# A change to a kernel

A Trainium2 kernel in raw Bass. Each change is traced through the code before it is run; then its result is given, and at the end why.

## The inputs

From the reference program:

~~~python
D_MODEL = 2048
BATCH = 1
SEQ = 256
DEPTH = 1
D_INNER_A = 3 * D_MODEL // 2
HEAD_DIM_A = 64
N_HEADS_A = D_INNER_A // HEAD_DIM_A
N_GROUPS_A = 8
HEADS_PER_GROUP = N_HEADS_A // N_GROUPS_A
D_STATE_A = 128
CONV_A = 4
CHUNK = 256
CONV_DIM_A = D_INNER_A + 2 * N_GROUPS_A * D_STATE_A
D_S5 = D_MODEL // 2
S5_GROUP = 16
N_GROUPS_S5 = D_S5 // S5_GROUP
S5_STATE = 64
D_FF = 256 * ((8 * D_MODEL // 3 + 255) // 256)
CONV_FFN = 3
EPS = 1e-6
DT_MIN = 1e-3
DT_MAX = 1e-1
EIG_MAX = -1e-4
IN_COLS = D_INNER_A + CONV_DIM_A + N_HEADS_A + D_S5 + 2 * D_MODEL
kernel_name = "hybrid_ssd_s5_gated_convffn"
~~~

The reference program's inputs, by name, type and shape:

~~~text
x: float32 [1, 256, 2048]
norm_mix_w: float32 [1, 2048]
w_in: float32 [1, 2048, 13360]
conv_a_w: float32 [1, 4, 5120]
conv_a_b: float32 [1, 5120]
dt_bias: float32 [1, 48]
a_log: float32 [1, 48]
d_a: float32 [1, 48]
norm_a_w: float32 [1, 3072]
w_proj_a: float32 [1, 3072, 2048]
s5_lam_re: float32 [1, 64, 64]
s5_lam_im: float32 [1, 64, 64]
s5_log_dt: float32 [1, 64]
s5_b_re: float32 [1, 64, 64, 16]
s5_b_im: float32 [1, 64, 64, 16]
s5_c_re: float32 [1, 64, 16, 64]
s5_c_im: float32 [1, 64, 16, 64]
s5_d: float32 [1, 1024]
w_s5_glu: float32 [1, 1024, 4096]
w_out: float32 [1, 2048, 2048]
norm_ffn_w: float32 [1, 2048]
w_up: float32 [1, 2048, 11264]
conv_ffn_w: float32 [1, 3, 11264]
conv_ffn_b: float32 [1, 11264]
w_down: float32 [1, 5632, 2048]
norm_final_w: float32 [2048]
~~~

## The kernel

This version passes the check below. Parts that the changes do not touch are left out, as marked.

~~~python
import math
from contextlib import ExitStack
import numpy as np
import concourse.bass as bass
from concourse import mybir
F32, F32R, I32 = mybir.dt.float32, mybir.dt.float32r, mybir.dt.int32
ALU, ACTF = mybir.AluOpType, mybir.ActivationFunctionType
ds = bass.ds
P = 128
L = 256
D_MODEL, D_INNER, D_S5, D_FF = 2048, 3072, 1024, 5632
HEADS, GROUPS = 48, 8
# ... lines 13 to 16 left out
KT = D_MODEL // P
S5T = 32
RING = 4
# ... lines 20 to 23 left out
UNIT0, GROUP0, N_UNITS, N_ALL = {}, {}, 0, 0
for _n, (_g, _q, _b) in PHASES.items():
    UNIT0[_n], GROUP0[_n] = N_UNITS, N_ALL
    N_UNITS, N_ALL = N_UNITS + _g * _q, N_ALL + _g
# ... lines 28 to 36 left out
TWO_PI = 6.2831850
class Tally:
    def __init__(self, eng, sem):
        self.eng, self.sem, self.n, self.i, self.per, self.start = eng, sem, 0, None, 0, 0
    def enter(self, i, per, first=0):
        self.i, self.per, self.first, self.start = i, per, first, self.n
    def leave(self, turns):
        assert self.n - self.start == self.per, f"{self.n - self.start} steps in a turn, not {self.per}"
        self.i, self.n = None, self.start + (turns - self.first) * self.per
# ... lines 46 to 51 left out
    def done(self, ins):
        self.begun(ins)
        self.hold()
def build_program(nc, a, out):
    ctx = ExitStack()
    with ctx:
        base = nc.sbuf_base + -nc.sbuf_base % 64
        room = nc.sbuf_usable_end - base
        K = 1024
# ... lines 61 to 67 left out
        act16 = at("act16", [P, KT, 2 * L], F32R, 48 * K)
        zx = at("zx", [P, 24, 2, L], F32, 80 * K)
# ... lines 70 to 73 left out
        gates = at("gates", [P, 32, L], F32, 128 * K)
        bc = at("bc", [P, GROUPS, 2, L], F32, 152 * K)
        xin = at("xin", [P, KT, L], F32, 152 * K)
        ub = at("ub", [P, 8, L], F32, 168 * K)
        h = at("h", [P, KT, L], F32, 168 * K)
        yb_hl = at("yb_hl", [P, 8, 2 * L], F32R, 181 * K)
# ... lines 80 to 92 left out
        s5p = at("s5p", [P, 21, S5T], F32, 120 * K)
# ... lines 94 to 96 left out
        W = 176 * K
# ... lines 98 to 104 left out
        dtt = at("dtt", [P, 2, HEADS], F32, W + 20480)
        dtw = at("dtw", [P, 7, L], F32, W)
        C = W + 21 * K
        hw = at("hw", [P, 2, L], F32, 189 * K)
        hsum = at("hsum", [P, 2, L], F32, C)
        tsum = at("tsum", [P, 2, L], F32, C + 2048)
# ... lines 111 to 114 left out
        rs = at("rs", [P, L], F32, C + 8832)
# ... lines 116 to 118 left out
        s5k = at("s5k", [P, 2, S5T], F32, C + 10368)
        dtp = at("dtp", [P, 3], F32, C + 10624)
        scr = nc.dram_tensor("decay_rows", (HEADS, L), F32).ap()
        psum = ctx.enter_context(nc.psum_tensor("psum", [P, 8, 512], F32))
# ... lines 123 to 127 left out
        DTT = psum[:, 5, 0:2 * HEADS].rearrange("p (s h) -> p s h", s=2)
# ... lines 129 to 133 left out
        hi_ready, lo_ready, unit_used, hsum_ready, sum_ready = map(
            sem, ("hi_ready", "lo_ready", "unit_used", "hsum_ready", "sum_ready"))
        dve_step, act_step, pool_step, const_ready = map(sem, ("dve_step", "act_step", "pool_step", "const_ready"))
        s5_square, s5_inv, dtp_in = sem("s5_square"), sem("s5_inv"), sem("dtp_in")
        xsq_used, xw_ready, xwhi_ready, xwlo_ready, u_ready, s5p_ready, hw_ready, hwhi_ready, hwlo_ready = map(
            sem, ("xsq_used", "xw_ready", "xwhi_ready", "xwlo_ready", "u_ready", "s5p_ready", "hw_ready", "hwhi_ready",
                  "hwlo_ready"))
        xsq_ready, sq_ready, sqacc_ready, ns_ready, rs_ready, v_ready, vhi_ready, vlo_ready = map(
            sem, ("xsq_ready", "sq_ready", "sqacc_ready", "ns_ready", "rs_ready", "v_ready", "vhi_ready", "vlo_ready"))
        dt_in, dt_exp, dt_row, dt_T, dt_v = map(sem, ("dt_in", "dt_exp", "dt_row", "dt_T", "dt_v"))
        iota_ready, angm_ready, tap_ready = map(sem, ("iota_ready", "angm_ready", "tap_ready"))
        th_ready, sincos, bu_ready, ang_ready, tab_ready, x5_ready, y5_ready, cz_ready, y5_out, y5_gelu, y5_hi, y5_lo = map(
            sem, ("th_ready", "sincos", "bu_ready", "ang_ready", "tab_ready", "x5_ready", "y5_ready", "cz_ready",
                  "y5_out", "y5_gelu", "y5_hi", "y5_lo"))
# ... lines 148 to 150 left out
        yz_ready, ysq_ready, yns_ready, yrs_ready, yv_ready, yhi_ready, ylo_ready = map(
            sem, ("yz_ready", "ysq_ready", "yns_ready", "yrs_ready", "yv_ready", "yhi_ready", "ylo_ready"))
        ga_sig, gb_sig, glu_sig, m_sum, m_hi, m_lo, conv2_done, silu2_done, f_sum, f_hi, f_lo = map(
            sem, ("ga_sig", "gb_sig", "glu_sig", "m_sum", "m_hi", "m_lo", "conv2_done", "silu2_done", "f_sum",
                  "f_hi", "f_lo"))
# ... lines 156 to 162 left out
        def _(sp):
# ... lines 164 to 186 left out
        def _(pool):
# ... lines 188 to 219 left out
            def horner(to, x, coefs):
                step.done(G.tensor_scalar(to, x, coefs[0], None, ALU.mult))
                for c in coefs[1:]:
                    both(to, to, c, x, ALU.add, ALU.mult)
            def mul(to, x, y, op=ALU.mult):
                step.done(G.tensor_tensor(to, x, y, op))
# ... lines 226 to 294 left out
            for n in range(2):
# ... lines 296 to 298 left out
                with pool.Fori(0, 8) as i:
                    pool.wait_ge(sqacc_ready, i + (9 * n + 1))
                    pool.wait_ge(sq_ready, i + (8 * n + 1))
                    nc.gpsimd.tensor_tensor(sqacc[:, :, :], sqacc[:, :, :], sq[:, :, :],
                                            ALU.add).then_inc(sqacc_ready, 1)
        @block.scalar
        def _(act):
            step = Tally(act, act_step)
            fn = nc.scalar.activation
            def split_hi(n, ahead=0):
                s = n % RING
                act.wait_ge(w_in[s], ahead * (16 // RING) + 16 * (n // RING + 1))
                if n >= RING:
                    act.wait_ge(unit_used, ahead + (n - RING + 1))
                fn(whi[:, s, :], raw[:, s, :], ACTF.Copy).then_inc(hi_ready, 1)
            def take_hsum(g, end, gi=0, ui=0):
                act.wait_ge(unit_used, ui + end)
                if g:
                    act.wait_ge(sum_ready, gi + g)
                tiles = slice(0, 2 if g else 1)
                fn(hsum[:, tiles, :], sums(g, 1)[:, tiles, :], ACTF.Copy).then_inc(hsum_ready, 1)
            def root(count, to):
                step.done(fn(rs[:, :], NS, ACTF.Ln, bias=EPS, scale=1.0 / count))
                fn(rs[:, :], rs[:, :], ACTF.Exp, scale=-0.5).then_inc(to, 1)
            def phase(name):
                groups, quads, per = PHASES[name]
                return groups // per, per, quads, UNIT0[name], GROUP0[name]
            def squares(c):
# ... lines 327 to 329 left out
                fn(xsq[:, c % 2], xin[:, 4 * c:4 * c + 4, :], ACTF.Square).then_inc(xsq_ready, 1)
            def weighed_hi(c):
                act.wait_ge(xw_ready, c + 1)
                fn(nw[:, 4 * c:4 * c + 4, 0:L], xin[:, 4 * c:4 * c + 4, :], ACTF.Copy).then_inc(xwhi_ready, 1)
# ... lines 334 to 338 left out
            squares(3)
            weighed_hi(2)
            split_hi(0)
# ... lines 342 to 370 stand in the diff
                step.done(fn(ang[:, 1, :], iota[:, :], ACTF.Identity, scale=f, bias=0.25))
                fn(angm[:, :, :], ang[:, :, :], ACTF.Identity, bias=MAGIC).then_inc(angm_ready, 1)
# ... lines 373 to 384 stand in the diff
                for t in range(2):
                    if name == "zx":
                        to, q = zx[:, ds(i * 4 + (r - 1 + t), 1), 1, :], i * 4 + (r - 1 + t)
                    else:
                        to, q = bc[:, ds(i * 4 + r, 1), t, :], i * 8 + (24 + 2 * r + t)
                    ins = fn(to.rearrange("p o n -> p (o n)"), cpad[:, t, 3:3 + L], ACTF.Identity,
                             scale=col("conv_a_w", q * 4 + 3), bias=col("conv_a_b", q))
# ... lines 392 to 397 stand in the diff
                    fn(to, to, ACTF.Silu).then_inc(z_done, 1)
                elif name == "zx":
                    act.wait_ge(conv_done, i * 2 + (r // 2 + 1))
                    act.nop(nofuse=True)
                    to = zx[:, ds(i * 4 + (r - 1), 2), 1, :]
                    fn(to, to, ACTF.Silu).then_inc(xbc_done, 1)
                else:
                    act.wait_ge(conv_done, i * per + (12 + r + 1))
                    to = bc[:, ds(i * 4 + r, 1), :, :].rearrange("p o c n -> p (o c) n")
# ... lines 407 to 439 stand in the diff
                step.leave(6)
            mixer_turn("bc", 0, 6, ("zx", 5, 3))
            mixer_turn("bc", 1, 7, ("bc", 0, 3))
            def group_root(g):
                act.wait_ge(yns_ready, g + 1)
                root(TPG * P, yrs_ready)
            def group_hi(g):
                act.wait_ge(yv_ready, g + 1)
                fn(y_hl[:, ds(g * TPG, TPG), 0:L], zx[:, ds(g * TPG, TPG), 1, :], ACTF.Copy).then_inc(yhi_ready, 1)
            def gate_turn(i, prev):
                _, per, quads, u0, g0 = phase("gate")
                def hi(j):
                    split_hi(u0 + j + RING, i * 8)
                def decay(half):
                    act.wait_ge(scan_ready, i * 2 + (half + 1))
                    fn(dec[half][:, :, :], dec[half][:, :, :], ACTF.Exp).then_inc(exp_ready, 1)
# ... lines 456 to 460 left out
                fn(bst[:, :], bc[:, ds(i, 1), 0, :].rearrange("p o n -> p (o n)"), ACTF.Copy).then_inc(staged, 1)
                fn(xst[:, :, :], zx[:, ds(i * TPG, TPG), 1, :], ACTF.Copy).then_inc(staged, 1)
# ... lines 463 to 484 left out
                fn(zx[:, ds(i * TPG, TPG), 0, :], zx[:, ds(i * TPG, TPG), 1, :], ACTF.Square).then_inc(ysq_ready, 1)
                take_hsum(g0 + 1, u0 + 8, i * 2, i * 8)
            gate_turn(0, None)
            with act.Fori(1, GROUPS) as i:
# ... lines 489 to 510 stand in the diff
            def merged_hi(g):
                act.wait_ge(m_sum, g + 1)
                fn(act16[:, ds(g, 1), 0:L], gates[:, ds(g, 1), :], ACTF.Copy).then_inc(m_hi, 1)
            def glu_turn(i, r, prev):
                _, per, quads, u0, g0 = phase("glu")
                to = gates[:, ds(i * 2 + (16 + r), 1), :]
                fn(to, to, ACTF.Sigmoid).then_inc(gb_sig, 1)
# ... lines 518 to 531 left out
            def weighed_h_hi(g):
                act.wait_ge(hw_ready, g + 1)
                act.nop(nofuse=True)
                fn(nw[:, ds(g * 2, 2), 0:L], hw[:, :, :], ACTF.Copy).then_inc(hwhi_ready, 1)
            def residual_phase(name, n, i, r, prev=None, last=False):
# ... lines 537 to 544 left out
                act.wait_ge(sum_ready, i * per + (g0 + r + 1))
                act.wait_ge(sqacc_ready, i * per + (9 * n + r + 1))
                fn(sq[:, :, :], h[:, ds(i * (2 * per) + 2 * r, 2), :], ACTF.Square).then_inc(sq_ready, 1)
# ... lines 548 to 559 left out
            def up_turn(i, r, prev, skip=0):
                _, per, quads, u0, g0 = phase("up")
# ... lines 562 to 589 left out
        def _(dve):
            step = Tally(dve, dve_step)
            V = nc.vector
            def split_lo(n, ahead=0):
                s = n % RING
                dve.wait_ge(hi_ready, ahead + (n + 1))
                V.tensor_tensor(wlo[:, s, :], raw[:, s, :], whi[:, s, :], ALU.subtract).then_inc(lo_ready, 1)
            def add_halves(to, g, gi=0):
                dve.wait_ge(hsum_ready, gi + (g + 1))
                tiles = slice(0, 2 if g else 1)
                V.tensor_tensor(to, sums(g, 0)[:, tiles, :], hsum[:, tiles, :], ALU.add).then_inc(sum_ready, 1)
            def wide_rs(n):
                return rs[:, :].rearrange("p (o n) -> p o n", o=1).to_broadcast([P, n, L])
            def horner(to, x, coefs):
                step.done(V.tensor_scalar(to, x, coefs[0], None, ALU.mult))
                for c in coefs[1:]:
                    step.done(V.scalar_tensor_tensor(to, to, c, x, ALU.add, ALU.mult))
            def mul(to, x, y, op=ALU.mult):
                step.done(V.tensor_tensor(to, x, y, op))
# ... lines 609 to 613 left out
            def weighed_lo(c):
                dve.wait_ge(xwhi_ready, c + 1)
                k = slice(4 * c, 4 * c + 4)
                V.tensor_tensor(nw[:, k, L:2 * L], xin[:, k, :], nw[:, k, 0:L], ALU.subtract).then_inc(xwlo_ready, 1)
# ... lines 618 to 625 left out
            split_lo(0)
            weighed_lo(3)
            for n in range(1, RING):
                split_lo(n)
# ... lines 630 to 677 stand in the diff
                V.scalar_tensor_tensor(ang[:, :, :], angm[:, :, :], MAGIC, ang[:, :, :], ALU.subtract,
                                       ALU.subtract).then_inc(ang_ready, 1)
            def s5_turn_back(r, count, first):
                if not first:
                    dve.wait_ge(x5_ready, count - 1)
                dve.wait_ge(tab_ready, count)
                dve.wait_ge(bu_ready, count)
                step.begun(V.tensor_tensor(rot1[:, :, :], BU[r % 2], cos2[r % 2], ALU.mult))
                step.begun(V.tensor_tensor(rot2[:, :, :], BU[r % 2], sin2[r % 2], ALU.mult))
            def s5_inputs(r, count, first):
                step.hold()
                if not (first and r < 2):
                    dve.wait_ge(y5_ready, count - 2)
                step.begun(V.tensor_tensor(st[r % 2][:, 0, :], rot1[:, 0, :], rot2[:, 1, :], ALU.add))
                step.begun(V.tensor_tensor(st[r % 2][:, 1, :], rot1[:, 1, :], rot2[:, 0, :], ALU.subtract))
# ... lines 693 to 701 left out
            def s5_states(r):
                step.hold()
                V.tensor_tensor(st[r % 2][:, 0, :], rot2[:, 0, :], rot3[:, 1, :], ALU.subtract)
                V.tensor_tensor(st[r % 2][:, 1, :], rot2[:, 1, :], rot3[:, 0, :], ALU.add).then_inc(x5_ready, 1)
            def conv_pair(to, tile, taps, w, b, ready, tap_done=False):
                for k in range(taps - (2 if tap_done else 1), -1, -1):
                    off = 3 - (taps - 1) + k
                    for t in range(2):
# ... lines 710 to 712 left out
                        else:
                            if not (tap_done and k == taps - 2):
                                step.hold(but=1)
                            ins = V.scalar_tensor_tensor(to[t], src, col(w, q * taps + k), to[t], ALU.mult, ALU.add)
                        if k or not t:
                            step.begun(ins)
                ins.then_inc(ready, 1)
            def s5_out(blk):
                dve.wait_ge(y5_ready, blk * 4 + 4)
                to = ub[:, ds(blk, 1), :].rearrange("p o n -> p (o n)")
# ... lines 723 to 735 stand in the diff
                else:
                    dve.wait_ge(tap_ready, i * per + (12 + r + 1))
                if name == "zx":
                    to = [zx[:, ds(i * 4 + (r - 1 + t), 1), 1, :].rearrange("p o n -> p (o n)") for t in range(2)]
                    conv_pair(to, i * 4 + (r - 1), 4, "conv_a_w", "conv_a_b", conv_done, True)
                else:
                    to = [bc[:, ds(i * 4 + r, 1), t, :].rearrange("p o n -> p (o n)") for t in range(2)]
                    conv_pair(to, i * 8 + (24 + 2 * r), 4, "conv_a_w", "conv_a_b", conv_done, True)
# ... lines 744 to 753 stand in the diff
                    before = (name, i, r - 1) if r else prev
# ... lines 755 to 773 stand in the diff
                            ins = V.tensor_copy(cz[rows, :, :, 16 * g:16 * g + 16],
                                                cfold[rows, :, ds(blk * 4, 4), :].rearrange("p c r n -> p r c n"))
                        ins.then_inc(cz_ready, 1)
                    s5_turn_on(r)
                    if not last:
                        s5_fractions(blk * 4 + (r + 2))
                    s5_states(r)
# ... lines 781 to 787 stand in the diff
                step.leave(6)
            mixer_turn("bc", 0, 6, ("zx", 5, 3))
            mixer_turn("bc", 1, 7, ("bc", 0, 3))
            def group_norm(g):
                dve.wait_ge(yrs_ready, g + 1)
                for k in range(TPG):
                    x = zx[:, ds(g * TPG + k, 1), 1, :].rearrange("p o n -> p (o n)")
                    ins = V.scalar_tensor_tensor(x, x, col("norm_a", g * TPG + k), rs[:, :], ALU.mult, ALU.mult)
                ins.then_inc(yv_ready, 1)
            def group_lo(g):
                q = ds(g * TPG, TPG)
                dve.wait_ge(yhi_ready, g + 1)
                V.tensor_tensor(y_hl[:, q, L:2 * L], zx[:, q, 1, :], y_hl[:, q, 0:L],
                                ALU.subtract).then_inc(ylo_ready, 1)
            def gate_turn(i, prev):
                _, per, quads, u0, g0 = phase("gate")
                def lo(j):
                    split_lo(u0 + j + RING, i * 8)
                def scan(half):
                    dve.wait_ge(dec_in[half], i * 32 + 32)
                    for k in range(HALF):
                        ins = V.tensor_tensor_scan(dec[half][:, k, :], dec[half][:, k, :], mask[:, :], 0.0,
                                                   ALU.add, ALU.mult)
                    ins.then_inc(scan_ready, 1)
                def blocks(half):
                    dve.wait_ge(exp_ready, i * 2 + (half + 1))
                    V.tensor_tensor(dec[half][:, :, :], dec[half][:, :, :],
                                    cbm[:, :].rearrange("p (o n) -> p o n", o=1).to_broadcast([P, HALF, ML]),
                                    ALU.mult).then_inc(m_ready, 1)
                lo(0)
                if prev is None:
                    group_sums("bc", 1, 3)
                    group_conv("bc", 1, 3)
# ... lines 821 to 826 stand in the diff
                for k in range(2):
                    ins = V.tensor_tensor(
                        xtok[:, k, :].rearrange("p (h n) -> p h n", h=HPG), XP[k].rearrange("p (h n) -> p h n", h=HPG),
# ... lines 830 to 841 stand in the diff
                lo(5)
                if prev is not None:
                    group_lo(prev)
                lo(6)
# ... lines 846 to 849 left out
                for k in range(TPG):
                    x = zx[:, ds(i * TPG + k, 1), 1, :].rearrange("p o n -> p (o n)")
                    ins = V.scalar_tensor_tensor(x, x, col("d_a", i * TPG + k), YY[k], ALU.mult, ALU.add)
                step.done(ins)
                q = ds(i * TPG, TPG)
                V.tensor_tensor(zx[:, q, 1, :], zx[:, q, 1, :], zx[:, q, 0, :], ALU.mult).then_inc(yz_ready, 1)
                lo(7)
                add_halves(gates[:, ds(i * 4 + 2, 2), :], g0 + 1, i * 2)
            gate_turn(0, None)
            with dve.Fori(1, GROUPS) as i:
# ... lines 860 to 881 stand in the diff
                mul(tsum[:, 0, :], tsum[:, 0, :], tsum[:, 1, :])
                mul(tsum[:, 0:1, :], tsum[:, 0:1, :], gb)
                V.tensor_tensor(ga, ga, tsum[:, 0:1, :], ALU.add).then_inc(m_sum, 1)
            def merged_lo(g):
                dve.wait_ge(m_hi, g + 1)
                to = act16[:, ds(g, 1), :]
                V.tensor_tensor(to[:, :, L:2 * L], gates[:, ds(g, 1), :], to[:, :, 0:L], ALU.subtract).then_inc(m_lo, 1)
            def glu_turn(i, r, prev):
                _, per, quads, u0, g0 = phase("glu")
# ... lines 891 to 906 left out
            def weigh_h(g):
                if not (isinstance(g, int) and g == 0):
                    dve.wait_ge(hwlo_ready, g)
                dve.wait_ge(sum_ready, g + (GROUP0["out"] + 1))
# ... lines 911 to 914 left out
            def weighed_h_lo(g):
                dve.wait_ge(hwhi_ready, g + 1)
                to = nw[:, ds(g * 2, 2), :]
                V.tensor_tensor(to[:, :, L:2 * L], hw[:, :, :], to[:, :, 0:L], ALU.subtract).then_inc(hwlo_ready, 1)
# ... lines 919 to 950 left out
            def up_turn(i, r, prev, skip=0):
                _, per, quads, u0, g0 = phase("up")
# ... lines 953 to 959 left out
                dve.wait_ge(sum_ready, i * 2 + (g0 + r + 1))
                dve.wait_ge(rs_ready, 2)
# ... lines 962 to 982 left out
            dve.wait_ge(sum_ready, N_ALL)
            dve.wait_ge(rs_ready, 3)
            for k in range(KT):
                ins = V.scalar_tensor_tensor(vn[:, k, :], h[:, k, :], col("norm_final", k), rs[:, :],
                                             ALU.mult, ALU.mult)
                if k % 4 == 3:
                    ins.then_inc(v_ready, 1)
        @block.tensor
        def _(pe):
            mm = nc.tensor.matmul
            def unit(name, r, q, act, i=0):
                groups, quads, per = PHASES[name]
                n, g = UNIT0[name] + r * quads + q, GROUP0[name] + r
                pe.wait_ge(lo_ready, i * (per * quads) + (n + 1))
                if q == 0 and g >= 1:
                    pe.wait_ge(sum_ready, i * per + (g - 1 if g >= 2 else g))
                s, b = n % RING, 2 * (g % 2)
                for k in range(4):
                    row = 4 * q + k
                    x = act[:, row + (KT if name == "down" and row >= KT else 0), :]
                    first, last = q == 0 and k == 0, q == quads - 1 and k == 3
                    for t in range(1 if name == "dt" else 2):
                        cols = slice(k * L + t * P, k * L + t * P + P)
                        mm(psum[:, b + t, :], whi[:, s, cols], x, start=first, stop=False)
                        ins = mm(psum[:, b + t, L:2 * L], wlo[:, s, cols], x[:, 0:L], start=False, stop=last)
                ins.then_inc(unit_used, 1)
# ... lines 1009 to 1013 left out
            for k in range(KT):
# ... lines 1015 to 1018 left out
                if k % 4 == 3:
                    ins.then_inc(ns_ready if c == 3 else xsq_used, 1)
            for q in range(4):
                pe.wait_ge(xwlo_ready, q + 1)
                unit("dt", 0, q, nw)
            with pe.Fori(0, 2) as i:
                for r in range(2):
                    for q in range(4):
                        unit("u", r, q, nw, i)
            pe.wait_ge(const_ready, 9)
            pe.wait_ge(dt_row, 1)
# ... lines 1030 to 1037 stand in the diff
                    ins = mm(YS5[32 * r:32 * r + 32], cz[:, r, k, :], st[r % 2][:, k, :], start=k == 0, stop=k == 1)
                ins.then_inc(y5_ready, 1)
            def mixer_turn(name, i, blk, prev):
                for r in range(4):
                    pe.wait_ge(b_in[r], blk * 32 + 32)
                    for k in range(2):
                        ins = mm(BU[r % 2][:, k, :], bz[:, r, k, :],
# ... lines 1045 to 1059 stand in the diff
                mixer_turn("bc", i, i + 6, i + 5)
            def group_squares(g):
                pe.wait_ge(ysq_ready, g + 1)
                ones_sum([zx[:, ds(g * TPG + t, 1), 0, :].rearrange("p o n -> p (o n)")
                          for t in range(TPG)]).then_inc(yns_ready, 1)
            def gate_turn(i, prev):
# ... lines 1066 to 1075 left out
                if prev is not None:
                    group_squares(prev)
                else:
# ... lines 1079 to 1084 stand in the diff
                mm(CB[:, 0:L], bst[:, 0:P], c, start=True, stop=True)
                mm(CB[:, L:ML], bst[:, P:L], c[:, P:L], start=True, stop=True).then_inc(cb_ready, 1)
                for k in range(2):
# ... lines 1088 to 1095 stand in the diff
                heads(1)
                unit("gate", 1, 2, act16, i)
                unit("gate", 1, 3, act16, i)
# ... lines 1099 to 1105 stand in the diff
                    for q in range(quads):
# ... lines 1107 to 1112 stand in the diff
            for name, src, ready, need in (("proj", y_hl, ylo_ready, lambda q: (4 * q + 3) // TPG + 1),
                                           ("glu", yb_hl, y5_lo, lambda q: 1),
                                           ("out", act16, m_lo, lambda q: 4 * q + 4),
# ... lines 1116 to 1122 left out
            ones_sum([sqacc[:, k, :] for k in range(2)]).then_inc(ns_ready, 1)
# ... lines 1124 to 1136 left out
def kernel(**inputs):
# ... lines 1138 to 1141 left out
    cut = np.cumsum([0, D_INNER, D_INNER, 1024, 1024, HEADS, D_S5, 2 * D_MODEL])
    z, x, b, c, dt, u, gate = (w_in[:, cut[k]:cut[k + 1]] for k in range(7))
# ... lines 1144 to 1176 left out
~~~

## The check

Each version is built for the chip and then run in the instruction-level simulator with its race detector on. The run must end, and the outputs must be finite and agree with the reference within bounds. A version can fail by a data race, a semaphore race, a deadlock, NaN or inf, wrong values, a read of memory that it has not written, or a refusal by the build. The simulator fills memory that was never written with NaN and refuses most reads of bytes that still belong to an earlier tile.

## Change 1, to the kernel above

~~~diff
--- before.py
+++ after.py
@@ -342,29 +342,35 @@
             weighed_hi(3)
             for n in range(1, RING):
                 split_hi(n)
-            act.wait_ge(ns_ready, 1)
-            root(D_MODEL, rs_ready)
             for j in range(4):
                 split_hi(RING + j)
             take_hsum(0, 4)
-            act.wait_ge(dtp_in, 16)
-            fn(dtp[0:HEADS, 2:3], dtp[0:HEADS, 1:2], ACTF.Exp).then_inc(dt_exp, 1)
-            act.wait_ge(dt_in, 1)
-            fn(dtw[0:HEADS, 2, :], dtw[0:HEADS, 1, :], ACTF.Exp).then_inc(dt_exp, 1)
-            act.wait_ge(th_ready, 1)
-            fn(s5p[:, 9, :], s5k[:, 0, :], ACTF.Sin, scale=TWO_PI).then_inc(sincos, 1)
-            fn(s5p[:, 10, :], s5k[:, 0, :], ACTF.Sin, scale=TWO_PI / 2).then_inc(sincos, 1)
-            turns, per, quads, u0, g0 = phase("u")
-            with act.Fori(0, turns) as i:
-                for r in range(per):
-                    for j in range(quads):
-                        split_hi(u0 + r * quads + j + RING, i * (per * quads))
-                        if j == 1:
-                            act.wait_ge(v_ready, i * 2 + (r + 1))
-                            act.nop(nofuse=True)
-                            q = ds(i * 8 + 4 * r, 4)
-                            fn(act16[:, q, 0:L], xin[:, q, :], ACTF.Copy).then_inc(vhi_ready, 1)
-                    take_hsum(g0 + r, u0 + (r + 1) * quads, i * per, i * (per * quads))
+            act.wait_ge(ns_ready, 1)
+            root(D_MODEL, rs_ready)
+            def group_hsum(name, i, r):
+                _, per, quads, u0, g0 = phase(name)
+                take_hsum(g0 + r, u0 + (r + 1) * quads, i * per, i * (per * quads))
+            def normed_hi(c):
+                act.wait_ge(v_ready, c + 1)
+                fn(act16[:, 4 * c:4 * c + 4, 0:L], xin[:, 4 * c:4 * c + 4, :], ACTF.Copy).then_inc(vhi_ready, 1)
+            for r in range(4):
+                for j in range(4):
+                    split_hi(UNIT0["u"] + r * 4 + j + RING)
+                    if r == 0 and j == 0:
+                        act.wait_ge(dtp_in, 16)
+                        fn(dtp[0:HEADS, 2:3], dtp[0:HEADS, 1:2], ACTF.Exp).then_inc(dt_exp, 1)
+                        act.wait_ge(dt_in, 1)
+                        fn(dtw[0:HEADS, 2, :], dtw[0:HEADS, 1, :], ACTF.Exp).then_inc(dt_exp, 1)
+                    if r == 0 and j == 3:
+                        act.wait_ge(th_ready, 1)
+                        fn(s5p[:, 9, :], s5k[:, 0, :], ACTF.Sin, scale=TWO_PI).then_inc(sincos, 1)
+                        fn(s5p[:, 10, :], s5k[:, 0, :], ACTF.Sin, scale=TWO_PI / 2).then_inc(sincos, 1)
+                    if r and j == 0:
+                        group_hsum("u", 0, r - 1)
+                    if r and j == 1:
+                        normed_hi(r - 1)
+                    if r == 3 and j == 2:
+                        normed_hi(3)
             def angles(tile):
                 f = s5k[:, 0, ds(tile, 1)]
                 step.begun(fn(ang[:, 0, :], iota[:, :], ACTF.Identity, scale=f))
@@ -373,12 +379,9 @@
             def sines(k, count):
                 act.wait_ge(ang_ready, count)
                 fn(tab[k][:, :, :], ang[:, :, :], ACTF.Sin, scale=-TWO_PI).then_inc(tab_ready, 1)
-            def group_hsum(name, i, r):
-                _, per, quads, u0, g0 = phase(name)
-                take_hsum(g0 + r, u0 + (r + 1) * quads, i * per, i * (per * quads))
             def group_tap(name, i, r):
                 _, per, quads, u0, g0 = phase(name)
-                if name == "zx" and r % 2 == 0:
+                if name == "u" or name == "zx" and r % 2 == 0:
                     return
                 act.wait_ge(sum_ready, i * per + (g0 + r + 1))
                 act.nop(nofuse=True)
@@ -392,6 +395,8 @@
                 ins.then_inc(tap_ready, 1)
             def group_silu(name, i, r):
                 _, per, quads, u0, g0 = phase(name)
+                if name == "u":
+                    return
                 if name == "zx" and r % 2 == 0:
                     act.wait_ge(sum_ready, i * per + (g0 + r + 1))
                     to = zx[:, ds(i * 4 + r, 2), 0, :]
@@ -407,33 +412,31 @@
                     fn(to, to, ACTF.Silu).then_inc(xbc_done, 1)
             def mixer_turn(name, i, blk, prev):
                 _, per, quads, u0, g0 = phase(name)
+                start = prev[0] == "u"
                 for r in range(per):
                     def hi(j):
                         split_hi(u0 + r * quads + j + RING, i * (per * quads))
                     before = (name, i, r - 1) if r else prev
                     last = name == "bc" and i == 1 and r == per - 1
-                    if before:
-                        group_hsum(*before)
+                    group_hsum(*before)
                     hi(0)
-                    if before:
-                        group_tap(*before)
+                    group_tap(*before)
                     if not last:
                         act.wait_ge(tab_ready, blk * 4 + (r + 1))
                         angles(blk * 4 + (r + 1))
                     hi(1)
-                    if before:
-                        group_silu(*before)
+                    group_silu(*before)
                     hi(2)
                     hi(3)
                     if not last:
-                        if before:
+                        if r or not start:
                             act.wait_ge(x5_ready, blk * 4 + r)
                         sines((r + 1) % 2, blk * 4 + (r + 2))
             act.wait_ge(iota_ready, 1)
             act.wait_ge(th_ready, 1)
             angles(0)
             sines(0, 1)
-            mixer_turn("zx", 0, 0, None)
+            mixer_turn("zx", 0, 0, ("u", 0, 3))
             with act.Fori(1, 6) as i:
                 step.enter(i, 8, 1)
                 mixer_turn("zx", i, i, ("zx", i - 1, 3))
@@ -489,22 +492,31 @@
                 step.enter(i, 1, 1)
                 gate_turn(i, i - 1)
                 step.leave(GROUPS)
-            group_root(GROUPS - 1)
-            group_hi(GROUPS - 1)
-            act.wait_ge(y5_out, 8)
-            fn(ub[:, :, :], ub[:, :, :], ACTF.Gelu_apprx_tanh).then_inc(y5_gelu, 1)
-            act.wait_ge(y5_gelu, 1)
-            act.wait_ge(ylo_ready, 8)
-            fn(yb_hl[:, :, 0:L], ub[:, :, :], ACTF.Copy).then_inc(y5_hi, 1)
-            act.wait_ge(sum_ready, GROUP0["proj"])
-            turns, per, quads, u0, g0 = phase("proj")
-            with act.Fori(0, turns) as i:
+            def proj_turn(i):
+                _, per, quads, u0, g0 = phase("proj")
+                start = isinstance(i, int)
                 for r in range(per):
-                    to = gates[:, ds(i * 4 + 2 * r, 2), :]
-                    fn(to, to, ACTF.Sigmoid).then_inc(ga_sig, 1)
                     for j in range(quads):
                         split_hi(u0 + r * quads + j + RING, i * (per * quads))
+                        if start and r == 0 and j == 0:
+                            group_root(GROUPS - 1)
+                        if start and r == 0 and j == 2:
+                            group_hi(GROUPS - 1)
+                        if j == 3:
+                            if start and r == 0:
+                                act.wait_ge(sum_ready, GROUP0["proj"])
+                            to = gates[:, ds(i * 4 + 2 * r, 2), :]
+                            fn(to, to, ACTF.Sigmoid).then_inc(ga_sig, 1)
+                    if start and r == 1:
+                        fn(ub[:, :, :], ub[:, :, :], ACTF.Gelu_apprx_tanh).then_inc(y5_gelu, 1)
                     take_hsum(g0 + r, u0 + (r + 1) * quads, i * per, i * (per * quads))
+                    if start and r == 1:
+                        act.wait_ge(y5_gelu, 1)
+                        act.wait_ge(ylo_ready, 8)
+                        fn(yb_hl[:, :, 0:L], ub[:, :, :], ACTF.Copy).then_inc(y5_hi, 1)
+            proj_turn(0)
+            with act.Fori(1, 4) as i:
+                proj_turn(i)
             def glu_sigmoid(g):
                 act.wait_ge(sum_ready, g + (GROUP0["glu"] + 1))
                 fn(tsum[:, 1, :], tsum[:, 1, :], ACTF.Sigmoid).then_inc(glu_sig, 1)
@@ -630,48 +642,81 @@
             for j in range(4):
                 split_lo(RING + j)
             add_halves(tsum[:, 0:1, :], 0)
-            dve.wait_ge(sum_ready, 1)
-            dve.wait_ge(rs_ready, 1)
-            mul(tsum[:, 0, :], tsum[:, 0, :], rs[:, :])
-            dve.wait_ge(dtp_in, 16)
             d = [dtw[0:HEADS, k, :] for k in range(7)]
-            step.done(V.tensor_scalar(d[0], tsum[0:HEADS, 0, :], dtp[0:HEADS, 0:1], None, ALU.add))
-            V.scalar_tensor_tensor(d[1], d[0], -1.0, d[0], ALU.mult, ALU.min).then_inc(dt_in, 1)
-            dve.wait_ge(dt_exp, 2)
-            step.done(V.tensor_scalar(d[3], d[2], 2.0, None, ALU.add))
-            step.done(V.reciprocal(d[3], d[3]))
-            mul(d[3], d[3], d[2])
-            mul(d[4], d[3], d[3])
-            horner(d[5], d[4], [1.0 / k for k in (13, 11, 9, 7, 5, 3)])
-            step.done(V.scalar_tensor_tensor(d[5], d[5], 1.0, d[3], ALU.add, ALU.mult))
-            step.done(V.tensor_scalar(d[0], d[0], 0.0, None, ALU.max))
-            step.done(V.scalar_tensor_tensor(d[6], d[5], 2.0, d[0], ALU.mult, ALU.add))
-            V.tensor_scalar(d[5], d[6], dtp[0:HEADS, 2:3], -1.0, ALU.mult, ALU.mult).then_inc(dt_row, 1)
+            def dt_inputs():
+                dve.wait_ge(sum_ready, 1)
+                dve.wait_ge(rs_ready, 1)
+                mul(tsum[:, 0, :], tsum[:, 0, :], rs[:, :])
+                dve.wait_ge(dtp_in, 16)
+                step.done(V.tensor_scalar(d[0], tsum[0:HEADS, 0, :], dtp[0:HEADS, 0:1], None, ALU.add))
+                V.scalar_tensor_tensor(d[1], d[0], -1.0, d[0], ALU.mult, ALU.min).then_inc(dt_in, 1)
+            def dt_quotient():
+                dve.wait_ge(dt_exp, 2)
+                step.done(V.tensor_scalar(d[3], d[2], 2.0, None, ALU.add))
+                step.done(V.reciprocal(d[3], d[3]))
+                mul(d[3], d[3], d[2])
+                mul(d[4], d[3], d[3])
+            def dt_series():
+                horner(d[5], d[4], [1.0 / k for k in (13, 11, 9, 7, 5, 3)])
+            def dt_rows():
+                step.done(V.scalar_tensor_tensor(d[5], d[5], 1.0, d[3], ALU.add, ALU.mult))
+                step.done(V.tensor_scalar(d[0], d[0], 0.0, None, ALU.max))
+                step.done(V.scalar_tensor_tensor(d[6], d[5], 2.0, d[0], ALU.mult, ALU.add))
+                V.tensor_scalar(d[5], d[6], dtp[0:HEADS, 2:3], -1.0, ALU.mult, ALU.mult).then_inc(dt_row, 1)
+            def normed(c):
+                x = xin[:, 4 * c:4 * c + 4, :]
+                V.tensor_tensor(x, x, wide_rs(4), ALU.mult).then_inc(v_ready, 1)
+            def normed_lo(c):
+                dve.wait_ge(vhi_ready, c + 1)
+                k = slice(4 * c, 4 * c + 4)
+                V.tensor_tensor(act16[:, k, L:2 * L], xin[:, k, :], act16[:, k, 0:L], ALU.subtract).then_inc(vlo_ready, 1)
+            def u_sums(r):
+                add_halves(ub[:, 2 * r:2 * r + 2, :], GROUP0["u"] + r)
+            def u_scaled(r):
+                dve.wait_ge(sum_ready, GROUP0["u"] + r + 1)
+                to = ub[:, 2 * r:2 * r + 2, :]
+                V.tensor_tensor(to, to, wide_rs(2), ALU.mult).then_inc(u_ready, 1)
+            def lo(j):
+                split_lo(UNIT0["u"] + j + RING)
+            lo(0)
+            dt_inputs()
+            lo(1)
+            dt_quotient()
+            lo(2)
+            dt_series()
+            lo(3)
+            dt_rows()
+            lo(4)
+            u_sums(0)
+            normed(0)
+            lo(5)
+            u_scaled(0)
+            lo(6)
+            normed_lo(0)
+            lo(7)
+            dve.wait_ge(s5_square, 1)
+            V.reciprocal(s5p[:, 15, :], s5p[:, 14, :]).then_inc(s5_inv, 1)
+            lo(8)
+            u_sums(1)
+            normed(1)
+            lo(9)
+            u_scaled(1)
+            lo(10)
+            normed_lo(1)
+            lo(11)
+            normed(2)
+            lo(12)
+            u_sums(2)
+            normed(3)
+            lo(13)
+            u_scaled(2)
+            normed_lo(2)
+            lo(14)
+            lo(15)
+            normed_lo(3)
             def phase(name):
                 groups, quads, per = PHASES[name]
                 return groups // per, per, quads, UNIT0[name], GROUP0[name]
-            dve.wait_ge(s5_square, 1)
-            V.reciprocal(s5p[:, 15, :], s5p[:, 14, :]).then_inc(s5_inv, 1)
-            turns, per, quads, u0, g0 = phase("u")
-            with dve.Fori(0, turns) as i:
-                step.enter(i, 0)
-                for r in range(per):
-                    x = xin[:, ds(i * 8 + 4 * r, 4), :]
-                    for j in range(quads):
-                        split_lo(u0 + r * quads + j + RING, i * (per * quads))
-                        if j == 0:
-                            V.tensor_tensor(x, x, wide_rs(4), ALU.mult).then_inc(v_ready, 1)
-                        if j == 2:
-                            dve.wait_ge(vhi_ready, i * 2 + (r + 1))
-                            to = act16[:, ds(i * 8 + 4 * r, 4), :]
-                            V.tensor_tensor(to[:, :, L:2 * L], x, to[:, :, 0:L], ALU.subtract).then_inc(vlo_ready, 1)
-                    to = ub[:, ds(i * 4 + 2 * r, 2), :]
-                    add_halves(to, g0 + r, i * per)
-                    dve.wait_ge(sum_ready, i * per + (g0 + r + 1))
-                    V.tensor_tensor(to, to, wide_rs(2), ALU.mult).then_inc(u_ready, 1)
-                step.leave(turns)
-            dve.wait_ge(dt_T, 1)
-            V.tensor_copy(dtt[:, :, :], DTT).then_inc(dt_v, 1)
             sin2, cos2 = [[tab[b][:, k:k + 1, :].to_broadcast([P, 2, L]) for b in range(2)] for k in range(2)]
             def s5_fractions(count):
                 dve.wait_ge(angm_ready, count)
@@ -723,13 +768,17 @@
                 V.scalar_tensor_tensor(to, to, col("s5_d", blk), YS5, ALU.mult, ALU.add).then_inc(y5_out, 1)
             def group_sums(name, i, r):
                 _, per, quads, u0, g0 = phase(name)
-                if name == "zx" and r % 2 == 0:
+                if name == "u":
+                    u_sums(3)
+                elif name == "zx" and r % 2 == 0:
                     add_halves(zx[:, ds(i * 4 + r, 2), 0, :], g0 + r, i * per)
                 else:
                     add_halves(cpad[:, :, 3:3 + L], g0 + r, i * per)
             def group_conv(name, i, r):
                 _, per, quads, u0, g0 = phase(name)
-                if name == "zx" and r % 2 == 0:
+                if name == "u":
+                    u_scaled(3)
+                if name == "u" or name == "zx" and r % 2 == 0:
                     return
                 if name == "zx":
                     dve.wait_ge(tap_ready, i * 2 + (r // 2 + 1))
@@ -744,10 +793,11 @@
             def cpad_free(name, i, r):
                 if name == "bc":
                     dve.wait_ge(conv_done, i * 4 + (12 + r + 1))
-                elif r % 2:
+                elif name == "zx" and r % 2:
                     dve.wait_ge(conv_done, i * 2 + (r // 2 + 1))
             def mixer_turn(name, i, blk, prev):
                 _, per, quads, u0, g0 = phase(name)
+                start = prev[0] == "u"
                 for r in range(per):
                     def lo(j):
                         split_lo(u0 + r * quads + j + RING, i * (per * quads))
@@ -755,19 +805,19 @@
                     last = name == "bc" and i == 1 and r == per - 1
                     tile = blk * 4 + r
                     lo(0)
-                    if before:
-                        group_sums(*before)
-                    s5_turn_back(r, blk * 4 + (r + 1), not before)
-                    if before:
-                        group_conv(*before)
-                    s5_inputs(r, blk * 4 + (r + 1), prev is None)
+                    group_sums(*before)
+                    s5_turn_back(r, blk * 4 + (r + 1), start and r == 0)
+                    group_conv(*before)
+                    s5_inputs(r, blk * 4 + (r + 1), start)
                     lo(1)
-                    if before:
-                        cpad_free(*before)
+                    if r == 0 and start:
+                        dve.wait_ge(dt_T, 1)
+                        V.tensor_copy(dtt[:, :, :], DTT).then_inc(dt_v, 1)
+                    cpad_free(*before)
                     s5_scan(r, tile)
                     lo(2)
                     if r == 0:
-                        if prev:
+                        if not start:
                             s5_out(blk - 1)
                         for g in range(2):
                             rows = slice(64 * g, 64 * g + 64)
@@ -781,7 +831,7 @@
                     lo(3)
             s5_fractions(1)
             dve.wait_ge(s5p_ready, 1)
-            mixer_turn("zx", 0, 0, None)
+            mixer_turn("zx", 0, 0, ("u", 0, 3))
             with dve.Fori(1, 6) as i:
                 step.enter(i, 4 * 8 + 2 * 5, 1)
                 mixer_turn("zx", i, i, ("zx", i - 1, 3))
@@ -821,6 +871,10 @@
                     s5_out(7)
                 scan(0)
                 lo(1)
+                if prev is None:
+                    lo(2)
+                    scan(1)
+                    lo(3)
                 dve.wait_ge(cb_ready, i + 1)
                 V.tensor_tensor(cbm[:, :], CB, mask_in[:, :], ALU.mult)
                 dve.wait_ge(xp_ready, i + 1)
@@ -830,12 +884,13 @@
                         dtt[:, k, ds(i * HPG, HPG)].rearrange("p (h o) -> p h o", o=1).to_broadcast([P, HPG, 64]),
                         ALU.mult)
                 step.done(ins)
-                lo(2)
-                scan(1)
+                if prev is not None:
+                    lo(2)
+                    scan(1)
+                blocks(0)
                 if prev is not None:
                     group_norm(prev)
-                blocks(0)
-                lo(3)
+                    lo(3)
                 add_halves(gates[:, ds(i * 4, 2), :], g0, i * 2)
                 blocks(1)
                 lo(4)
@@ -860,22 +915,28 @@
                 step.enter(i, 2, 1)
                 gate_turn(i, i - 1)
                 step.leave(GROUPS)
-            group_norm(GROUPS - 1)
-            group_lo(GROUPS - 1)
-            dve.wait_ge(y5_hi, 1)
-            V.tensor_tensor(yb_hl[:, :, L:2 * L], ub[:, :, :], yb_hl[:, :, 0:L], ALU.subtract).then_inc(y5_lo, 1)
-            turns, per, quads, u0, g0 = phase("proj")
-            with dve.Fori(0, turns) as i:
-                step.enter(i, 2)
+            def proj_turn(i):
+                _, per, quads, u0, g0 = phase("proj")
+                start = isinstance(i, int)
                 for r in range(per):
                     for j in range(quads):
                         split_lo(u0 + r * quads + j + RING, i * (per * quads))
+                        if start and r == 0 and j == 0:
+                            group_norm(GROUPS - 1)
+                        if start and r == 0 and j == 2:
+                            group_lo(GROUPS - 1)
                     add_halves(tsum[:, :, :], g0 + r, i * per)
                     dve.wait_ge(sum_ready, i * per + (g0 + r + 1))
                     dve.wait_ge(ga_sig, i * per + (r + 1))
                     to = gates[:, ds(i * 4 + 2 * r, 2), :]
                     mul(to, tsum[:, :, :], to)
-                step.leave(turns)
+            proj_turn(0)
+            dve.wait_ge(y5_hi, 1)
+            V.tensor_tensor(yb_hl[:, :, L:2 * L], ub[:, :, :], yb_hl[:, :, 0:L], ALU.subtract).then_inc(y5_lo, 1)
+            with dve.Fori(1, 4) as i:
+                step.enter(i, 2, 1)
+                proj_turn(i)
+                step.leave(4)
             def merge(g):
                 gb, ga = gates[:, ds(g + 16, 1), :], gates[:, ds(g, 1), :]
                 dve.wait_ge(glu_sig, g + 1)
@@ -1030,8 +1091,7 @@
             for k in range(2):
                 ins = nc.tensor.transpose(DTT[:, k, :], dtw[0:HEADS, 6, k * P:k * P + P], ident[0:HEADS, 0:HEADS])
             ins.then_inc(dt_T, 1)
-            pe.wait_ge(u_ready, 4)
-            pe.wait_ge(vlo_ready, 4)
+            pe.wait_ge(u_ready, 1)
             def s5_product(r, tile):
                 pe.wait_ge(x5_ready, tile + 1)
                 for k in range(2):
@@ -1045,15 +1105,22 @@
                                  ub[:, ds(blk, 1), :].rearrange("p o n -> p (o n)"), start=True, stop=True)
                     ins.then_inc(bu_ready, 1)
                     for q in range(3):
+                        if prev is None and r == 0:
+                            pe.wait_ge(vlo_ready, q + 1)
                         unit(name, r, q, act16, i)
                     if r:
+                        if r == 1 and prev is None:
+                            pe.wait_ge(dt_v, 1)
                         if r == 1:
                             pe.wait_ge(cz_ready, blk + 1)
                         s5_product(r - 1, blk * 4 + (r - 1))
                     elif prev is not None:
                         s5_product(3, prev * 4 + 3)
+                    if prev is None and r == 0:
+                        pe.wait_ge(vlo_ready, 4)
                     unit(name, r, 3, act16, i)
             mixer_turn("zx", 0, 0, None)
+            pe.wait_ge(u_ready, 4)
             with pe.Fori(1, 6) as i:
                 mixer_turn("zx", i, i, i - 1)
             with pe.Fori(0, 2) as i:
@@ -1079,6 +1146,7 @@
                     unit("gate", 0, 1, act16, i)
                     s5_product(3, 31)
                     unit("gate", 0, 2, act16, i)
+                    unit("gate", 0, 3, act16, i)
                     pe.wait_ge(y5_out, 8)
                 pe.wait_ge(staged, i * 2 + 2)
                 c = bc[:, ds(i, 1), 1, :].rearrange("p o n -> p (o n)")
@@ -1088,8 +1156,9 @@
                     for t in range(TPG):
                         ins = nc.tensor.transpose(XP[k][:, t * P:t * P + P], xst[:, t, k * P:k * P + P], ident[:, :])
                 ins.then_inc(xp_ready, 1)
-                for q in range(1 if prev is not None else 3, 4):
-                    unit("gate", 0, q, act16, i)
+                if prev is not None:
+                    for q in range(1, 4):
+                        unit("gate", 0, q, act16, i)
                 unit("gate", 1, 0, act16, i)
                 heads(0)
                 unit("gate", 1, 1, act16, i)
@@ -1099,7 +1168,6 @@
             gate_turn(0, None)
             with pe.Fori(1, GROUPS) as i:
                 gate_turn(i, i - 1)
-            group_squares(GROUPS - 1)
             def plain_turn(name, i, src, ready=None, need=None):
                 groups, quads, per = PHASES[name]
                 for r in range(per):
@@ -1107,6 +1175,8 @@
                         if ready is not None and r == 0:
                             pe.wait_ge(ready, need(q))
                         unit(name, r, q, src, i)
+                        if name == "proj" and ready is not None and r == 0 and q == 0:
+                            group_squares(GROUPS - 1)
                         if name == "up" and ready is not None and r == 0 and q == 2:
                             pe.wait_ge(sqacc_ready, 9)
                             ones_sum([sqacc[:, k, :] for k in range(2)]).then_inc(ns_ready, 1)
~~~

### Trace

1. Hunks in order.
 - ACT start: `split_hi(RING+j)` and `take_hsum(0, 4)` move ahead of `ns_ready`/`root`. The `u` Fori becomes an unrolled 4x4 loop with `group_hsum("u", 0, r - 1)` after `j == 0` of the next group. It touches raw/whi slots, hsum, dtp, dtw, s5p and act16.
 - ACT `group_tap`, `group_silu` and `mixer_turn` accept `("u", 0, 3)`.
 - ACT proj: turn 0 is peeled, and root, y_hl, Gelu and yb_hl move inside it.
 - DVE start: the dt chain is cut into pieces between `lo(j)` calls; `normed`, `normed_lo`, `u_sums` and `u_scaled` are added.
 - DVE mixer: `u_sums(3)`/`u_scaled(3)` and the dtt copy move into the first zx turn.
 - DVE gate: turn 0 moves `lo(2)`, `scan(1)` and `lo(3)` earlier.
 - DVE proj: turn 0 is peeled.
 - PE: `u_ready` and `vlo_ready` waits are split and a `dt_v` wait is added; gate turn 0 runs unit q=3 early; `group_squares` moves after proj unit 0.

2. Numbering of units and groups. The dt units are issued first: DVE and ACT split 0..3, and `take_hsum(0, 4)` needs `unit_used` 4 for group 0. So dt has four units and group 0. The PE runs `unit("u", r, q, nw, i)` for i in 0..1, r in 0..1, q in 0..3, next in order. Hence `UNIT0["u"]` = 4 and `GROUP0["u"]` = 1. The removed wait `v_ready, i * 2 + (r + 1)` with `for r in range(per)` agrees with per = 2.

3. Early ACT order. Does moving `split_hi(4..7)` ahead of `root` stall anything? They wait for `unit_used` 1..4, and the dt units need `lo_ready` 1..4 plus `xwlo_ready`, none of which needs rs. `take_hsum(0,4)` then waits for 4. `root` needs `ns_ready` 1, which the PE raises before dt. This closes: no link leads back to a later ACT instruction.

4. First trip of u. DVE `lo(0)` is `split_lo(8)`, which waits for `hi_ready` 9. ACT `split_hi(8)` waits for `unit_used` 5, meaning unit 4 (u group 0, q=0). That unit waits for `sum_ready` with g = 1, i = 0, so the value is 1. `add_halves(tsum, 0)` stands before `lo(0)`, so the wait is met. The dt exponentials follow at ACT `r == 0 and j == 0`, and need `dt_in`, raised by `dt_inputs()` after `lo(0)`. `dt_quotient()` after `lo(1)` needs `dt_exp` 2. ACT issues both before `split_hi(9)`'s successors pile up, and `lo(1)` needs only `hi_ready` 10, after `dt_in`. This closes.

5. Second group. DVE `lo(4)` is `split_lo(12)`, needing `hi_ready` 13. ACT `split_hi(12)` waits for `unit_used` 9, meaning unit 8, which is r=1, q=0, i=0. There g = 2, so `i * per + (g - 1)` is 1, already reached. After it ACT runs `group_hsum("u", 0, 0)`, which waits for `unit_used` 8 and `sum_ready` 1, and raises `hsum_ready` 2. DVE `u_sums(0)` then raises `sum_ready` to 2. `normed(0)` writes xin after the `rs_ready` wait in `dt_inputs`; ACT `normed_hi(0)` waits for `v_ready` 1, and `normed_lo(0)` for `vhi_ready` 1. This trip runs through.

6. Third group, the middle trip. Is the one-group lag still allowed when the PE Fori turns to i = 1?
 - PE unit 12 is `unit("u", 0, 0, nw, 1)`. In it g = `GROUP0["u"] + 0` = 1, so the line `pe.wait_ge(sum_ready, i * per + (g - 1 if g >= 2 else g))` takes the second arm: 1*2 + 1 = 3. The global group is 3, for which the other arm would amount to 2, but the tested g is the base value 1.
 - `sum_ready` reaches 1 with dt, 2 with `u_sums(0)` and 3 with `u_sums(1)`.
 - DVE order is `lo(7)`, reciprocal, `lo(8)`, `u_sums(1)`. `lo(8)` is `split_lo(4 + 8 + 4)` = `split_lo(16)`, waiting for `hi_ready` 17.
 - ACT reaches r = 2, j = 0: `split_hi(16)` waits for `unit_used` 16 - 4 + 1 = 13, which is the completion of unit 12.
 - Unit 12 waits for `sum_ready` 3.

7. Can anything open that ring? The only increments of `sum_ready` in this stretch are in `add_halves`. `u_sums(1)` stands after `lo(8)` on DVE, and it also needs `hsum_ready` 3, from `group_hsum("u", 0, 1)`, which stands on ACT after the same `split_hi(16)`. Waits stop an engine's own stream, so nothing behind them issues. `unit_used` is incremented once per PE unit, so 12 is its highest value. The old loop placed `add_halves` at the end of each group, before the next group's first split; it reached `sum_ready` 3 before `split_lo(16)`. The diff leaves `unit` and the PE u Fori unaltered. The ring therefore holds: PE at `sum_ready` 3 holding 2, ACT at `unit_used` 13 holding 12, DVE at `hi_ready` 17 holding 16.

8. Does the same lag hurt in zx? `GROUP0["zx"]` is 5, so even r = 0 takes the `g - 1` arm, which trails by one group. The lag is sound there: zx unit q=0 of the first turn waits for `sum_ready` 4, reached by `u_sums(2)` after `lo(12)`. At u's last group, i=1 and r=1, g = 2 gives 2 + 1 = 3. Only unit 12 is tight.

9. Conflicts before the stop. Group 2 writes banks 0,1 after `sum_ready` 1, when the dt sums have been read. Group 1 uses banks 2,3. The act16 writes for c = 0 hit columns 0:L on ACT and L:2L on DVE, and the PE u loop reads nw, not act16. `normed(0)` rewrites xin after DVE has seen `xwhi_ready` 4 in `weighed_lo(3)`, so ACT's reads are over. `normed_lo(0)` reads xin after ACT's `vhi_ready`. No unordered pair shows.

10. Later places, briefly.
 - PE zx waits for `vlo_ready` q+1 per unit, and row 4q..4q+3 matches chunk q.
 - `u_ready` 1 covers ub tiles 0,1 for block 0; 4 comes before blocks 1 on.
 - `dt_v` precedes `s5_product` into its bank, guarding the DTT read.
 - In gate turn 0 the early unit q=3 needs its split, already made four units ahead.
 - proj's `group_squares` follows unit 0, and ACT's `group_root` follows its j=0 split, which needs only that unit.
 None of these is reached in execution.

11. Weighing. The forecast fault is the three-engine ring at unit 12. It depends on counts rather than timing, so it occurs on every schedule, and it comes early in the run. Nothing found earlier is a race, NaN or a refused operand. The expected end is a stop with PE, ACT and DVE waiting on one another.

Verdict before the run: it deadlocks (chance of passing: 3 in 100).

### Result

The version deadlocked.

~~~text
DeadlockException: Deadlock detected!
simulate(): machine quiescent with 50 timeline(s) still parked — deadlock:
  core 0 I-10959: parked on SemWait { wait: SyncWait { sync_type: semaphore, id: 120, ant_name: Some("lo_ready"), wait_mode: sem_ge_reg, wait_value: None, wait_reg: Some("SP_tmp_201") }, receive_overhead_ns: 0 }
  core 0 I-11083: parked on SemWait { wait: SyncWait { sync_type: semaphore, id: 158, ant_name: Some("bu_ready"), wait_mode: sem_ge_reg, wait_value: None, wait_reg: Some("Pool_tmp_1625") }, receive_overhead_ns: 8 }
  core 0 I-1862: parked on SemWait { wait: SyncWait { sync_type: semaphore, id: 121, ant_name: Some("unit_used"), wait_mode: sem_ge_imm, wait_value: Some(13), wait_reg: None }, receive_overhead_ns: 8 }
  core 0 I-3862: parked on SemWait { wait: SyncWait { sync_type: semaphore, id: 119, ant_name: Some("hi_ready"), wait_mode: sem_ge_imm, wait_value: Some(17), wait_reg: None }, receive_overhead_ns: 7 }
[cut]
~~~

## Trying a fix

Steps 6 and 7 found this ring. The parked `unit_used` 13 is ACT's and `hi_ready` 17 is DVE's; the message is cut before PE's `sum_ready`. Group 3 needs only count 2, so PE must number the u groups without `i`, as ACT and DVE now do.

~~~diff
--- before.py
+++ after.py
@@ -1083,8 +1083,7 @@
                 pe.wait_ge(xwlo_ready, q + 1)
                 unit("dt", 0, q, nw)
-            with pe.Fori(0, 2) as i:
-                for r in range(2):
-                    for q in range(4):
-                        unit("u", r, q, nw, i)
+            for r in range(4):
+                for q in range(4):
+                    unit("u", r, q, nw)
             pe.wait_ge(const_ready, 9)
             pe.wait_ge(dt_row, 1)
~~~

With `r` from 0 to 3, `unit` waits for `sum_ready` 1, 1, 2 and 3; units 4 to 19, their banks and their slots stay the same. Count 2 still means that group 1's sums have left banks 2 and 3. `u_sums(0)` supplies it before `lo(8)`, and `u_sums(1)` supplies 3 before `lo(12)`. The remaining risk is a second fault in the unreached mixer, gate or proj reordering, whose left-out lines cannot be checked. Chance of passing: 80 in 100.

The patched version passed the check.

The run confirms that the ring is gone and that the unreached mixer, gate and proj hunks pass together, though none was tested alone; the patched version was not run on a chip. It cures the fault and gives up the PE's own u loop for unrolled units. "PE must number the u groups without `i`" is too strong: any wait that asks unit 12 for 2 suffices. No printed line shows another place to mend.

## Why change 1 failed

Deciding rule, from the code: a unit's wait may name only a sum that is issued without the waiting unit. The special case in `unit` for g = 1 tests the base group, while the wait value adds `i * per`; so the case meant for the first u group also caught the first group of the second trip.

Splits run four units ahead: `split_hi(16)` waits for unit 12, and `split_lo(16)` waits for it. Before the change, each turn of the u loop ended with its group's `add_halves`, ahead of the next turn's first split; group 2's sum thus came before `split_lo(16)`, so unit 12's wait for 3 could be met.

A chip would hang too. The waits can never be met on any schedule, and the Trainium skill's page "Debugging Trainium Hangs" lists unsatisfiable semaphore waits as a cause of hangs.

The trace in hindsight. The forecast was right. Step 6 decided it and step 7 closed the ring; both hold when recounted.

Step 10's claim that `dt_v` guards `s5_product` "into its bank" rests on left-out lines, since the place of YS5 is not printed. The deadlocked run reached none of the places in step 10. The patched version keeps them and passed, which settles those doubts for the simulator only.

To carry over. When a change moves a group's sum behind a weight split that waits for a later matmul unit, recompute each matmul wait on that sum for every loop trip, the first unit of a later trip included. Check whether a special case tests the base group number while the wait value uses the loop index.
